# A change to a kernel

A Trainium2 kernel in Tile. Each change is traced through the code before it is run; then its result is given, and at the end why.

## The inputs

From the reference program:

~~~python
D_MODEL = 1024
BATCH = 1
SEQ = 256
DEPTH = 4
N_MIXERS = 3
N_CONV_LAYERS = (DEPTH + 2) // 3
N_LRU_LAYERS = (DEPTH + 1) // 3
N_MLA_LAYERS = DEPTH // 3
CONV_WIDTH = 3
LRU_WIDTH = 1280
LRU_BLOCKS = 10
LRU_BLOCK_W = LRU_WIDTH // LRU_BLOCKS
LRU_CONV_WIDTH = 4
LRU_C = 8.0
MLA_HEADS = 8
Q_LORA_RANK = 384
KV_LORA_RANK = 256
QK_NOPE_DIM = 128
QK_ROPE_DIM = 64
V_HEAD_DIM = 128
ROPE_THETA = 10000.0
Q_BLOCK = 128
D_FF = ((8 * D_MODEL // 3 + 255) // 256) * 256
NORM_EPS = 1e-6
DEPTH_2 = 2
GRID_W = 64
CTX_LEN = 256
N_MIXERS_2 = 2
N_ATT_LAYERS = (DEPTH_2 + 1) // 2
N_MLSTM_LAYERS = DEPTH_2 // 2
ATT_HEADS = 8
ATT_KV_HEADS = 2
ATT_GROUP = ATT_HEADS // ATT_KV_HEADS
ATT_HEAD_DIM = D_MODEL // ATT_HEADS
ROPE_PAIRS_PER_AXIS = ATT_HEAD_DIM // 4
MLSTM_HEADS = 4
MLSTM_V_DIM = D_MODEL // MLSTM_HEADS
MLSTM_QK_DIM = MLSTM_V_DIM // 2
MLSTM_CONV_W = 3
MLSTM_CHUNK = 64
D_FF_2 = 2816
N_MOD = 9
DEEPNORM_ALPHA = (2.0 * DEPTH_2) ** 0.25
LN_EPS = 1e-5
RMS_EPS = 1e-6
def setup_inputs(seed=0):
    out = dict(first_inputs(seed))
    for name, value in second_inputs(seed + 1).items():
        if name != "x":
            out[name + "_2"] = value
    return out
def setup_inputs(seed=0):
    import zlib
    import numpy as np
    out = dict(_drawn_inputs(seed))
    spreads = {}
    factors = {'lru_conv_b': 8.0,
     'lru_gate_a_b': 8.0,
     'lru_gate_x_b': 8.0,
     'mla_q_norm': 8.0,
     'mla_kv_norm': 8.0,
     'mla_qn_norm': 8.0,
     'mla_qr_norm': 8.0,
     'mla_kn_norm': 8.0,
     'mla_kr_norm': 8.0,
     'ctx_2': 5.026,
     'ada_b_2': 6.459,
     'att_q_gain_2': 25.854,
     'att_k_gain_2': 26.404,
     'ml_conv_w_2': 2.725,
     'ml_conv_b_2': 64.0,
     'ml_norm_g_2': 47.738}
    for name, (base, spread) in spreads.items():
        noise = np.random.default_rng([zlib.crc32(name.encode()), seed]).standard_normal(out[name].shape)
        drawn = base * np.exp(spread * noise) if base else spread * noise
        out[name] = __import__('jax').numpy.asarray(drawn.astype(out[name].dtype))
    for name, factor in factors.items():
        out[name] = (out[name] * factor).astype(out[name].dtype)
    return out
~~~

## The kernel

This version passes the check below. Parts that the changes do not touch are left out, as marked.

~~~python
import math
from contextlib import ExitStack, contextmanager
import numpy as np
import concourse.bass as bass
import concourse.tile as tile
from concourse import mybir
F32 = mybir.dt.float32
F32R = mybir.dt.float32r
BF16 = mybir.dt.bfloat16
I32 = mybir.dt.int32
AF = mybir.ActivationFunctionType
ALU = mybir.AluOpType
AX = mybir.AxisListType
P = 128
D = 1024
KD = 8
DFF = 2816
NCH = DFF // P
ALPHA = 4.0 ** 0.25
# ... lines 20 to 50 left out
class K:
    def __init__(self, ctx, tc, A, out, taps):
        self.ctx, self.tc, self.nc, self.A, self.out, self.taps = ctx, tc, tc.nc, A, out, taps
        self.cp = ctx.enter_context(tc.tile_pool(name="cp", bufs=1))
        self.wp = ctx.enter_context(tc.tile_pool(name="wp", bufs=1))
        self.ps = ctx.enter_context(tc.tile_pool(name="ps", bufs=1, space=bass.MemoryType.PSUM))
        dr = ctx.enter_context(tc.tile_pool(name="dr", bufs=1, space=bass.MemoryType.DRAM))
        self.mrow = [[dr.tile([72 * P], F32, name=f"mrow{l}{v}", tag=f"mrow{l}{v}") for v in range(2)] for l in range(2)]
        self.ph = None
        self.blk = None
        self.fill = []
# ... lines 62 to 67 stand in the diff
        with self.tc.tile_pool(name=name, bufs=1) as p:
            self.blk = p
            yield
    @contextmanager
    def phase(self, name):
        with self.tc.tile_pool(name=name, bufs=1) as p:
            old, self.ph = self.ph, p
            self.pool_lo = POOL_LO[name.rstrip("0123_")]
            yield
            self.ph = old
    def t(self, shape, tag, bufs=1, dt=F32):
        return self.ph.tile(shape, dt, name=tag, tag=tag, bufs=bufs)
    def b(self, shape, tag, bufs=1, dt=F32):
        return self.blk.tile(shape, dt, name=tag, tag=tag, bufs=bufs)
    def c(self, shape, tag, bufs=1, dt=F32):
        return self.cp.tile(shape, dt, name=tag, tag=tag, bufs=bufs)
    def mm_bank(self):
# ... lines 85 to 90 stand in the diff
        n = 3 * len(terms)
        i = 0
        for lh, ll, rh, rl in terms:
            for a, b in ((lh, rh), (lh, rl), (ll, rh)):
                ins = self.nc.tensor.matmul(out, a, b, start=(i == 0), stop=(i == n - 1))
                i += 1
        return ins
# ... lines 98 to 100 left out
    def pipeline(self, items, lag):
        depth = max(len(it) for it in items)
        for i in range(len(items) + lag * (depth - 1)):
            for s in range(depth):
                j = i - s * lag
                if 0 <= j < len(items) and s < len(items[j]):
                    items[j][s]()
    def rsqrt(self, src, n, scale, eps, tag):
        nc = self.nc
# ... lines 110 to 116 stand in the diff
        r = raw[:, 0 : views[1] * views[2]].rearrange("p (k c) -> p k c", c=views[2])
        n = views[2] // parts
        for i in range(parts):
            self.nc.sync.dma_start(r[:, :, i * n : (i + 1) * n], views[0][:, :, i * n : (i + 1) * n])
# ... lines 121 to 138 left out
    def b_unit(self, w, c0, parts=1):
        raw = self.load_raw((w[:, c0 : c0 + 256].rearrange("(k p) c -> p k c", p=P), KD, 256), parts)
        return [lambda j=j: self.split_w(raw[:, :, j * P : (j + 1) * P], "b") for j in range(2)]
    def a_unit(self, w, c0):
        raw = self.load_raw((w[:, c0 : c0 + 256].rearrange("(k p) c -> p k c", p=P), KD, 256))
        ts = [self.split_w(raw[:, 4 * j : 4 * j + 4, :], "b") for j in range(2)]
        return lambda k: (ts[k // 4][0][:, k % 4, :], ts[k // 4][1][:, k % 4, :])
    def rows(self, w, r, n, c0=0, c1=D, kind="a"):
        raw = self.load_raw((w[r * P : (r + n) * P, c0:c1].rearrange("(r p) c -> p r c", p=P), n, c1 - c0))
        out = []
        for j in range(n):
            hi, lo = self.split_w(raw[:, j : j + 1, :], kind)
            out.append((hi[:, 0, :], lo[:, 0, :]))
        return out
    def consts(self):
# ... lines 154 to 157 left out
        self.mhalf = self.c([P, 8], "mhalf")
        nc.vector.memset(self.mhalf, -0.5)
        self.ones = self.c([P, P], "ones")
        nc.vector.memset(self.ones, 1.0)
        rows = []
        f = lambda a: a.rearrange("a (k p) -> (a k) p", p=P)
        ff = lambda a: a.rearrange("a b (k p) -> (a b k) p", p=P)
        rows += [("mix_norm", f(A["mix_norm"]), 32), ("conv_w", ff(A["conv_w"]), 48), ("pad0", None, 48)]
        rows += [("lru_conv_w", ff(A["lru_conv_w"]), 40), ("lru_conv_b", f(A["lru_conv_b"]), 10)]
        rows += [("lru_ba", A["lru_gate_a_b"][0], 10), ("lru_bx", A["lru_gate_x_b"][0], 10)]
        rows += [("lam", f(A["lru_lambda"]), 10), ("q_norm", f(A["mla_q_norm"]), 3), ("kv_norm", f(A["mla_kv_norm"]), 2)]
        rows += [("qn", A["mla_qn_norm"], 1), ("kn", A["mla_kn_norm"], 1)]
        rows += [("ml_conv_w", ff(A["ml_conv_w_2"]), 24), ("ml_conv_b", f(A["ml_conv_b_2"]), 8), ("ml_norm_g", f(A["ml_norm_g_2"]), 8)]
        rows += [("ffn_norm", f(A["ffn_norm"]), 32), ("pad1", None, 97)]
        rows += [("ada_b", f(A["ada_b_2"]), 144), ("ln_g", ff(A["ln_g_2"]), 48), ("ln_b", ff(A["ln_b_2"]), 48)]
        rows += [("c", f(A["c_2"]), 8), ("c_ctx", A["c_ctx_2"].rearrange("(k p) -> k p", p=P), 8)]
        assert sum(n for _, _, n in rows) == 640
# ... lines 175 to 177 left out
        st = [stage[:, i] for i in range(5)]
        nc.vector.memset(st[0], 0.0)
        nc.gpsimd.memset(st[2], 0.0)
        off = 0
        later = []
        for name, view, n in rows:
            self.vidx[name] = off
            a = 0
            while a < n:
                i, r = (off + a) // P, (off + a) % P
                m = min(n - a, P - r)
                if view is not None:
                    if i == 0:
                        nc.scalar.dma_start(st[i][r : r + m, :], view[a : a + m, :])
                    else:
                        later.append((st[i][r : r + m, :], view[a : a + m, :]))
# ... lines 194 to 197 left out
        def finish(i):
            tr = self.tr_bank()
            nc.tensor.transpose(tr[:, 0:P], st[i], self.ident)
            nc.vector.tensor_copy(self.vecs[:, i * P : (i + 1) * P], tr[:, 0:P])
        finish(0)
        self.load_vecs = lambda: [nc.gpsimd.dma_start(a, b) for a, b in later]
        self.late = lambda: [finish(i) for i in (1, 2, 3, 4)]
    def vec(self, name, j=0, n=1):
# ... lines 206 to 212 stand in the diff
        for k2 in range(KD // 2):
            tr = self.tr_bank().rearrange("p (a n) -> p a n", a=2)
            for kk in range(2):
# ... lines 216 to 218 left out
            for kk in range(2):
                k = 2 * k2 + kk
                g = gain(k)
                hi = xh[:, k, 0:256]
                nc.scalar.activation(hi, tr[:, kk, :], AF.Copy, scale=g)
                nc.vector.scalar_tensor_tensor(xl[:, k, 0:256], tr[:, kk, :], g, hi.bitcast(F32), ALU.mult, ALU.subtract)
        return xh, xl
# ... lines 226 to 234 left out
        tr = self.tr_bank()
# ... lines 236 to 242 left out
    def down(self, hid, wts, tiles, evac, bank=None):
        for t in tiles:
            for f in range(2):
                dn = (bank or self.dn_bank)()
                self.mm3(
                    dn,
                    [
                        (h[0][:, t * P : (t + 1) * P], h[1][:, t * P : (t + 1) * P],
                         w[0][:, f * 512 : (f + 1) * 512], w[1][:, f * 512 : (f + 1) * 512])
                        for h, w in zip(hid, wts)
                    ],
                )
                evac(t, f, dn)
    def down_last(self, hid, wts):
        tf = [(t, f) for t in range(2) for f in range(2)]
        banks = [self.mm_bank() for _ in tf]
        for c, (h, w) in enumerate(zip(hid, wts)):
            for (t, f), bank in zip(tf, banks):
                ts, fs = slice(t * P, (t + 1) * P), slice(f * 512, (f + 1) * 512)
                for i, (a, b) in enumerate(((0, 0), (0, 1), (1, 0))):
# ... lines 263 to 270 left out
    def hid_tiles(self, bufs=4):
        return self.t([P, 512], "hh", bufs=bufs, dt=F32R), self.t([P, 512], "hl", bufs=bufs, dt=F32R)
    def run_fill(self, n):
        for i in range(n):
            if self.fill:
                load, go = self.fill.pop(0)
# ... lines 277 to 279 left out
    def proj_b(self, outs, blocks, xt, c0, c1):
        xh, xl = xt
        for k in range(KD):
            for out, (wh, wl) in zip(outs, blocks):
                for i, (a, b) in enumerate(((wh, xh), (wh, xl), (wl, xh))):
                    ins = self.nc.tensor.matmul(
                        out, a[:, k, :], b[:, k, c0:c1], start=(k == 0 and i == 0), stop=(k == KD - 1 and i == 2)
                    )
        return ins
    def ffn1(self, l, ctx=None):
        nc, A = self.nc, self.A
        wgu, wdn = A["ffn_w_gu"][l], A["ffn_w_down"][l]
        with self.phase(f"ffn{l}"):
            xh, xl = self.to_xt(self.res, lambda k: self.vec("ffn_norm", l * 8 + k))
            rs = self.rms_stats(self.res)
            pend = None
            for c0 in range(0, DFF, 512):
                n = min(512, DFF - c0)
                kt = 1024 // n
                banks = [[self.mm_bank()[:, 0:n] for _ in range(2)] for _ in range(2)]
                for kr in range(0, KD, 2 * kt):
# ... lines 301 to 306 left out
                    for ks in (0, kt):
                        for i in range(2):
                            wh, wl = self.split_w(raws[i][:, ks : ks + kt, :], "b")
                            for t in range(2):
                                ts = slice(t * P, (t + 1) * P)
                                for kk in range(kt):
                                    k = kr + ks + kk
                                    for p, (a, b) in enumerate(((xh, wh), (xh, wl), (xl, wh))):
                                        nc.tensor.matmul(
                                            banks[i][t], a[:, k, ts], b[:, kk, :],
                                            start=(k == 0 and p == 0), stop=(k == KD - 1 and p == 2),
                                        )
                wts = []
# ... lines 320 to 330 left out
                hids = []
                for b2 in range(n // 256):
# ... lines 333 to 339 left out
                    hh, hl = self.hid_tiles()
# ... lines 341 to 344 left out
                pend = (hids, wts)
# ... lines 346 to 361 left out
    def conv_layer(self, l, j):
        nc, A = self.nc, self.A
        w, wo = A["conv_w_in"][j], A["conv_w_out"][j]
        tap = lambda i, f: self.vec("conv_w", (j * 3 + i) * 8 + f)
        with self.phase(f"conv{j}"):
# ... lines 367 to 373 left out
            pend = None
            for g in range(KD // 2):
                units = [self.b_unit(w, s * D + g * 256, 2 if l == g == 0 and s == 1 else 1) for s in (1, 2, 0)]
                hh, hl = self.hid_tiles()
                wts = None
                if g == 0:
                    bk = [self.mm_bank() for _ in range(4)]
                    first = [[bk[0][:, 0:256], bk[2][:, 0:256], bk[2][:, 256:512]], [bk[1][:, 0:256], bk[3][:, 0:256], bk[3][:, 256:512]]]
# ... lines 382 to 385 left out
                for jj in range(2):
                    f = 2 * g + jj
                    if g == 0:
                        outs = first[jj]
                    else:
                        ch, bb = self.mm_bank(), self.mm_bank()
                        outs = [ch[:, 0:256], ch[:, 256:512], bb[:, 0:256]]
# ... lines 393 to 407 left out
                    if jj == 0:
                        wts = self.rows(wo, 2 * g, 2)
                    if pend and jj == 1:
                        self.down(*pend, (0, 1), self.add_res)
                pend = ([(hh[:, i * 256 : (i + 1) * 256], hl[:, i * 256 : (i + 1) * 256]) for i in range(2)], wts)
# ... lines 413 to 450 left out
    def lru_layer(self, l):
        nc, A = self.nc, self.A
        w, wo = A["lru_w_in"][0], A["lru_w_out"][0]
        W = 1280
        tap = lambda i, f: self.vec("lru_conv_w", i * 10 + f)
        with self.phase("lru"):
# ... lines 457 to 464 left out
            def gates(g):
# ... lines 466 to 481 left out
            for g in range(5):
# ... lines 483 to 485 left out
                if g == 0:
                    bank2 = self.mm_bank()
                    outs = [bank[:, 0:256], bank2[:, 0:256]]
                    self.proj_b(outs, [b() for b in blocks], xt, 0, 256)
                else:
                    outs = [bank[:, 0:256], bank[:, 256:512]]
# ... lines 492 to 503 left out
            pend = []
            for g in range(5):
# ... lines 506 to 524 left out
                hh, hl = self.hid_tiles()
                self.hilo(hh, hl, gate.rearrange("p a n -> p (a n)"))
                wts = self.rows(wo, 2 * g, 2)
# ... lines 528 to 575 left out
    def rope64(self, x, t, n, bufs=2):
# ... lines 577 to 590 left out
    def mla_layer(self, l):
        nc, A = self.nc, self.A
        wd, wq, wkv, wo = A["mla_w_down"][0], A["mla_w_uq"][0], A["mla_w_ukv"][0], A["mla_w_o"][0]
        sc = 1.0 / math.sqrt(192.0)
        i128, i64 = 128.0**-0.5, 64.0**-0.5
        with self.phase("mla"):
            xh, xl = self.to_xt(self.res, lambda k: self.vec("mix_norm", l * 8 + k))
# ... lines 598 to 653 left out
            def kv_item(q4, hp, t):
                ts = slice(t * P, (t + 1) * P)
                h0 = q4 * 4 + hp * 2
                st = {}
                def s0():
                    if q4 not in wkvs:
                        wkvs[q4] = self.rows(wkv, 0, 2, q4 * 1024, (q4 + 1) * 1024)
                    wts = wkvs[q4]
                    bank = self.mm_bank()
                    cw = slice(hp * 512, (hp + 1) * 512)
                    self.mm3(bank, [(ch[:, 3 + k, ts], cl[:, 3 + k, ts], wts[k][0][:, cw], wts[k][1][:, cw]) for k in range(2)])
# ... lines 665 to 674 left out
                    st["kn"] = kn
                def s1():
                    tr = self.tr_bank()
                    for i in range(2):
                        nc.tensor.transpose(tr[:, i * P : (i + 1) * P], st["kn"][:, i, :], self.ident)
# ... lines 680 to 683 left out
            def q_item(q4, hp, t):
                ts = slice(t * P, (t + 1) * P)
                h0 = q4 * 4 + hp * 2
                st = {}
                def s0():
                    if q4 not in wqs:
                        wqs[q4] = []
                        for k in range(3):
                            wqs[q4] += self.rows(wq, k, 1, q4 * 768, (q4 + 1) * 768)
                    wts = wqs[q4]
                    bank = self.mm_bank()[:, 0:384]
                    cw = slice(hp * 384, (hp + 1) * 384)
                    self.mm3(bank, [(ch[:, k, ts], cl[:, k, ts], wts[k][0][:, cw], wts[k][1][:, cw]) for k in range(3)])
# ... lines 697 to 712 left out
                    st["qn"], st["ro"] = qn, self.rope64(qr, t, 2, 3)
                def s1():
                    tr = self.tr_bank()
                    for i in range(2):
                        nc.tensor.transpose(tr[:, i * P : (i + 1) * P], st["qn"][:, i, :], self.ident)
                    nc.tensor.transpose(tr[:, 256:384], st["ro"].rearrange("p a b -> p (a b)"), self.ident)
# ... lines 719 to 723 left out
            def attend(h):
                hp = slice((h % 2) * 64, (h % 2) * 64 + 64)
                st = {}
                def s0():
                    for t in range(2):
                        n = (t + 1) * P
                        ts = slice(t * P, (t + 1) * P)
                        s = self.mm_bank()[:, 0:n]
                        nc.tensor.matmul(s, QT[:, h, ts], KT[:, h, 0:n], start=True, stop=False)
                        nc.tensor.matmul(s, QR[hp, h // 2, ts], krt[hp, 0:n], start=False, stop=True)
                        p = self.t([P, 256], "p", bufs=6)
                        if t:
                            nc.scalar.copy(p[:, 0:P], s[:, 0:P])
                        nc.vector.tensor_tensor(p[:, t * P : n], s[:, t * P : n], mask, ALU.add)
                        nb = self.t([P, 1], "nb", bufs=4)
                        nc.vector.tensor_reduce(nb, p[:, 0:n], AX.X, ALU.max)
                        nc.vector.tensor_scalar(nb, nb, -sc, None, ALU.mult)
                        sm = self.t([P, 1], "sm", bufs=4)
                        nc.scalar.activation(p[:, 0:n], p[:, 0:n], AF.Exp, bias=nb, scale=sc, accum_out=sm)
                        nc.vector.reciprocal(sm, sm)
                        nc.vector.tensor_scalar(p[:, 0:n], p[:, 0:n], sm, None, ALU.mult)
                        st[t] = p
                def s1():
                    pt = self.t([P, 2, 256], "pt", bufs=2)
                    for t in range(2):
                        n = (t + 1) * P
                        tr = self.tr_bank()
                        for kt in range(t + 1):
                            nc.tensor.transpose(tr[:, kt * P : (kt + 1) * P], st[t][:, kt * P : (kt + 1) * P], self.ident)
                        nc.scalar.copy(pt[:, 0 : t + 1, t * P : (t + 1) * P], tr[:, 0:n].rearrange("p (a b) -> p a b", b=P))
                    st["pt"] = pt
                def s2():
                    pt = st["pt"]
                    o = self.dn_bank()[:, 0:256]
                    nc.tensor.matmul(o, V[0][:, h, :], pt[:, 0, :], start=True, stop=False)
                    nc.tensor.matmul(o[:, P:256], V[1][:, h, :], pt[:, 1, P:256], start=False, stop=True)
                    self.hilo(oh[:, h, :], ol[:, h, :], o)
                return [s0, s1, s2]
            def out_item(g):
                def s0():
                    wts = self.rows(wo, 2 * g, 2)
                    self.down([(oh[:, 2 * g + i, :], ol[:, 2 * g + i, :]) for i in range(2)], wts, (0, 1), self.add_res)
                return [s0]
            unit(448, 64)
            unit(256, 0)
            rkv = norms((1, 2))
            unit(0, 0)
            kq = self.c([P, 2, KD, 256], "xh")
            oo = self.c([P, 2, KD, 256], "xl", dt=F32R)
            KT, QT, oh, ol = kq[:, 0], kq[:, 1], oo[:, 0], oo[:, 1]
            c_xt((3, 4))
            norms((0,))
            k_rope(rkv)
            q4t = [(q4, hp, t) for q4 in range(2) for hp in range(2) for t in range(2)]
            kv = [kv_item(*a) for a in q4t]
            qi = [q_item(*a) for a in q4t]
            at = [attend(h) for h in range(8)]
            first = kv[3][0]
            def third():
                first()
                c_xt((0, 1, 2))
            kv[3][0] = third
            items = kv[0:4] + qi[0:4]
            items += [kv[4], at[0], kv[5], kv[6], at[1], kv[7], qi[4], at[2], qi[5], qi[6], at[3], qi[7]]
            items += [at[4], out_item(0), at[5], out_item(1), at[6], at[7]]
            self.pipeline(items, 2)
            for g in (2, 3):
                out_item(g)[0]()
# ... lines 792 to 801 left out
    def ada_finish(self, l):
        nc = self.nc
        fold = self.fold.rearrange("p a b -> p (a b)")
        rows = self.c([P, 2, 512], "adaacc")
        for v in range(2):
# ... lines 807 to 817 left out
            row = rows[:, v, 0:P]
            nc.vector.tensor_copy(row[0:nk], tr[0:nk, 0:P])
            nc.sync.dma_start(self.mrow[l][v][0 : nk * P].rearrange("(k p) -> k p", p=P), row[0:nk])
    def ada_unit(self, l, u):
# ... lines 822 to 824 left out
        st = {}
# ... lines 826 to 831 left out
        def step(q):
# ... lines 833 to 838 left out
            def go(raw):
                if q == 0:
                    st["acc"] = self.c([P, 2, 512], "adaacc")
                acc = st["acc"]
                for k in range(2):
                    for v in range(both):
# ... lines 845 to 847 left out
                        elif v == 0:
# ... lines 849 to 855 left out
        return [step(q) for q in range(4)]
# ... lines 857 to 860 left out
    def ln_rows(self, l, i, factor):
        g = self.b([P, D], "lng")
        b = self.b([P, D], "lnb")
        self.bc_row(g, self.A["ln_g_2"][l, i], D)
        self.bc_row(b, self.A["ln_b_2"][l, i], D)
        if factor != 1.0:
            self.nc.scalar.mul(g, g, factor)
            self.nc.scalar.mul(b, b, factor)
        return g, b
    def ln_stats(self, t):
        nc = self.nc
        z = self.res[t]
        st = self.c([P, 2, 6], "bst", bufs=2)
        for f in range(2):
            nc.vector.bn_stats(st[:, f, :], z[:, f * 512 : (f + 1) * 512])
        mv = self.c([P, 2], "mv", bufs=2)
        nc.vector.bn_aggr(mv, st.rearrange("p a b -> p (a b)"))
        return mv, self.rsqrt(mv[:, 1:2], 1, 1.0, 1e-5, "lnr")
# ... lines 879 to 886 stand in the diff
        nc.vector.tensor_scalar(a, self.mod[l][:, v, ms * 8 : ms * 8 + 8], 1.0, None, ALU.add)
        if ln is None:
            return a, self.mod[l][:, v, msh * 8 : msh * 8 + 8]
        b = self.c([P, 8], f"modb{v}", bufs=2)
        o = (ln[0] * 3 + ln[1]) * 8
# ... lines 892 to 896 left out
    def mod_xt(self, xt, v, a, b, src=None, pool=None):
        nc = self.nc
        xh, xl = xt
        src = src or self.res[2 * v : 2 * v + 2]
        cols = slice(v * 256, (v + 1) * 256)
        for k2 in range(KD // 2):
# ... lines 903 to 917 left out
            self.hilo(xh[:, ks, cols], xl[:, ks, cols], xm)
    def residual(self, v, ln):
        nc = self.nc
        for t in (2 * v, 2 * v + 1):
            if ln is None:
                nc.scalar.mul(self.res[t], self.res[t], ALPHA)
# ... lines 924 to 929 stand in the diff
            fs = slice(f * 512, (f + 1) * 512)
            tmp = self.t([P, 516], "gtmp", bufs=3)[:, 0:512]
            nc.vector.tensor_tensor(tmp, dn, gates[t // 2][:, fs], ALU.mult)
            e = nc.vector if fast else nc.gpsimd
            e.tensor_tensor(self.res[t][:, fs], self.res[t][:, fs], tmp, ALU.add)
        return evac
    def finish(self, downs, nv, l, ln, ms, msh, nres):
        rows = self.ln_rows(*ln, ALPHA)
# ... lines 938 to 949 stand in the diff
            self.residual(0, rows)
            if nres == 2:
                self.residual(1, rows)
        return xt, late
    def ffn2(self, l, i, mg, xt, late, order, after):
        nc, A = self.nc, self.A
        wi, wo = A["ffn_w_in_2"][l, i], A["ffn_w_out_2"][l, i]
# ... lines 957 to 963 stand in the diff
            nc.scalar.activation(sl, ga[:, 0:N], AF.Silu)
            nc.vector.scalar_tensor_tensor(hd, sl, 0.5, up[:, 0:N], ALU.mult, ALU.mult)
            self.hilo(hh[:, 0:N], hl[:, 0:N], hd)
        pend = None
        with self.phase(f"ffn_{l}{i}"):
            for g in range(NCH // 2):
                c = 2 * g
                gu = self.b_unit(wi, c * P), self.b_unit(wi, DFF + c * P)
                hids, wts = [], None
                if g == 0:
                    ws = [gu[i][j]() for j in range(2) for i in range(2)]
                    banks = [self.mm_bank() for _ in range(4)]
                    for i_, v in enumerate(order):
# ... lines 977 to 980 left out
                    for j in range(2):
                        hids.append(self.hid_tiles())
                        elementwise(banks[2 * j], banks[2 * j + 1], *hids[j])
                    wts = self.rows(wo, c, 2)
                    self.gates = [self.gate_bc(l, mg, v) for v in range(nv)]
                    evac, fast = self.add_gated(self.gates), self.add_gated(self.gates, True)
                else:
                    for j in range(2):
                        bank = [self.mm_bank() for _ in range(2)]
                        for i_ in range(2):
                            self.proj_b([bank[i_][:, 0:N]], [gu[i_][j]()], xt, 0, N)
# ... lines 992 to 998 stand in the diff
                    self.stop_ahead = g == 8
                    self.run_fill(4)
# ... lines 1001 to 1010 stand in the diff
        w, wo = A["att_w_in_2"][0], A["att_w_out_2"][0]
        i128 = 128.0**-0.5
        xh, xl = xt
        with self.phase("att"):
# ... lines 1015 to 1024 left out
            def proj_item(u, t, pre=None):
                ts = slice(t * P, (t + 1) * P)
                st = {}
                def s0():
# ... lines 1029 to 1032 left out
                    bank = self.mm_bank()[:, 0:256]
                    self.mm3(bank, [(xh[:, k, ts], xl[:, k, ts], *units[u](k)) for k in range(KD)])
# ... lines 1035 to 1057 left out
                    st["qs"] = qs
                def s1():
                    dst = KT if u == 4 else QT[:, 2 * u : 2 * u + 2, :]
                    tr = self.tr_bank()
                    for i in range(2):
                        nc.tensor.transpose(tr[:, i * P : (i + 1) * P], st["qs"][:, i * P : (i + 1) * P], self.ident)
                    nc.scalar.copy(dst[:, :, ts], tr[:, 0:256].rearrange("p (a b) -> p a b", b=P))
                return [s0] if u == 5 else [s0, s1]
            ot = []
            pts = {}
            def attend(g, t, hh):
# ... lines 1069 to 1071 left out
                h = 4 * g + hh
                st = {}
                def s0():
                    s = self.mm_bank()[:, 0:n]
                    nc.tensor.matmul(s, QT[:, h, t * P : (t + 1) * P], KT[:, g, k0:512], start=True, stop=True)
                    nb = self.t([P, 1], "nb", bufs=4)
                    nc.vector.tensor_reduce(nb, s, AX.X, ALU.max)
                    nc.vector.tensor_scalar(nb, nb, -i128, None, ALU.mult)
                    p = self.t([P, 516], "gtmp", bufs=3)[:, 0:n]
                    sm = self.t([P, 1], "sm", bufs=4)
                    nc.scalar.activation(p, s, AF.Exp, bias=nb, scale=i128, accum_out=sm)
                    nc.vector.reciprocal(sm, sm)
                    nc.vector.tensor_scalar(p, p, sm, None, ALU.mult)
                    st["p"] = p
                def s1():
                    if hh == 0:
                        pts[g, t] = [self.b([P, D], n_).rearrange("p (a n) -> p a n", a=2) for n_ in ("lng", "lnb")[: nk // 2]]
                    tr = self.tr_bank()
                    for kt in range(nk):
                        nc.tensor.transpose(tr[:, kt * P : (kt + 1) * P], st["p"][:, kt * P : (kt + 1) * P], self.ident)
                    for i in range(nk // 2):
                        src = tr[:, i * 256 : (i + 1) * 256].rearrange("p (a b) -> p a b", b=P)
                        dst = pts[g, t][i][:, :, hh * P : (hh + 1) * P]
# ... lines 1095 to 1098 left out
                def s2():
                    if not ot:
                        ot.extend(self.xt())
                    oh, ol = ot
                    o = self.dn_bank()
# ... lines 1104 to 1107 left out
                        )
                    ts = slice(t * P, (t + 1) * P)
                    self.hilo(
                        oh[:, 4 * g : 4 * g + 4, ts], ol[:, 4 * g : 4 * g + 4, ts], o.rearrange("p (a b) -> p a b", b=P)
# ... lines 1112 to 1124 stand in the diff
            items += [proj_item(u, t) for u in range(4) for t in range(4)]
            self.pipeline(items, 2)
            self.gates = [self.gate_bc(0, 5, v) for v in range(2)]
            items = [attend(0, t, hh) for t in range(4) for hh in range(4)]
            outs = [out_item(g, t) for g in range(2) for t in range(4)]
            rest = [attend(1, t, hh) for t in range(4) for hh in range(4)]
            for i, it in enumerate(rest):
                items.append(it)
# ... lines 1133 to 1143 stand in the diff
        w, wo = A["ml_w_in_2"][0], A["ml_w_out_2"][0]
        i128 = 128.0**-0.5
        xh, xl = xt
        ones, ident = self.ones, self.ident
        KO = (0, 2, 3, 1)
        with self.phase("mlstm"):
# ... lines 1150 to 1154 left out
            graw = self.t([P, KD, 16], "graw")
# ... lines 1156 to 1161 left out
            def qk_block(f, blocks):
                ns = 1 if f < 4 else 2
                N = 256 * ns
                bank = self.mm_bank()
# ... lines 1166 to 1185 left out
            def gates_mm():
# ... lines 1187 to 1189 left out
                gps = self.mm_bank()
# ... lines 1191 to 1207 left out
            def cumsums():
# ... lines 1209 to 1214 left out
                for (t, d), terms in plan.items():
                    for i, (m, src) in enumerate(terms):
# ... lines 1217 to 1220 left out
                for d in range(2):
                    for i, src in enumerate((2, 3)):
# ... lines 1223 to 1231 left out
            def maxima_rows():
                out = []
                for d in range(2):
                    tr = self.tr_bank()
                    order = (0, 1, 2, 3) if d == 0 else (1, 0, 2, 3)
                    for i, t in enumerate(order):
# ... lines 1238 to 1244 left out
                    out.append(rt)
# ... lines 1246 to 1264 left out
            def v_proj(h):
                V = self.t([P, 4, 256], "V", bufs=2)
                wk = self.a_unit(w, 1024 + h * 256)
                for t in range(4):
                    ts = slice(t * P, (t + 1) * P)
                    bank = self.mm_bank()[:, 0:256]
                    self.mm3(bank, [(xh[:, k, ts], xl[:, k, ts], *wk(k)) for k in range(KD)])
                    nc.scalar.copy(V[:, t, :], bank)
                Vs[h] = V
            def o_proj(h):
                O = self.t([P, 2, 256], "O", bufs=2)
                wk = self.a_unit(w, 2048 + h * 256)
                for t in range(2):
                    ts = slice(t * P, (t + 1) * P)
                    bank = self.mm_bank()[:, 0:256]
                    self.mm3(bank, [(xh[:, k, ts], xl[:, k, ts], *wk(k)) for k in range(KD)])
                    nc.scalar.activation(O[:, t, :], bank, AF.Tanh, scale=0.5)
                Os[h] = O
            def weights(h):
                rb = []
                for d in range(2):
                    bank = self.mm_bank()
                    for i, kt in enumerate(KO):
                        nc.tensor.matmul(
                            bank[:, i * P : (i + 1) * P], R[:, kt, d, h : h + 1].broadcast_to([P, P]), ident, start=True, stop=True
                        )
                    rb.append(bank)
                whs = self.c([P, 2, 512], "adaacc")
                for t in range(2):
                    s = self.dn_bank()
                    nc.tensor.matmul(s, QT[:, h, t * P : (t + 1) * P], kts[h // 2][:, h % 2, :], start=True, stop=True)
                    den = self.t([P, 2], "den", bufs=2)
                    dg = slice(0, P) if t == 0 else slice(384, 512)
                    df, dh = 1 - t, t
                    rest = slice(P, 512) if t == 0 else slice(0, 384)
                    half = slice(0, 384) if t == 0 else slice(P, 512)
                    sw = []
                    for d in (df, dh):
                        if d == df:
                            W, allc, cols = self.t([P, 512], "wf", bufs=2), slice(0, 512), rest
                        else:
                            W, allc, cols = whs[:, t, 0:384], half, slice(P, 384)
                        o = allc.start
                        at = lambda c: W[:, c.start - o : c.stop - o]
                        nc.vector.tensor_tensor(at(dg), rb[d][:, dg], mask[:, d, :], ALU.add)
                        b = nm[:, t, d, h : h + 1]
                        nc.scalar.activation(at(cols), rb[d][:, cols], AF.Exp, bias=b)
                        nc.scalar.activation(at(dg), at(dg), AF.Exp, bias=b)
                        nc.vector.scalar_tensor_tensor(
                            W, s[:, allc], i128, W, ALU.mult, ALU.mult, accum_out=den[:, d : d + 1]
                        )
                        sw.append(W)
                    nd = self.t([P, 2], "nd", bufs=2)
                    nc.vector.tensor_scalar(nd, den, -1.0, None, ALU.mult)
                    nc.vector.tensor_tensor(den, den, nd, ALU.max)
                    nc.vector.tensor_tensor(den, den, em[:, t, :, h], ALU.max)
                    nc.vector.reciprocal(den, den)
                    pm = sw[0]
                    nc.vector.tensor_scalar(pm, pm, den[:, df : df + 1], None, ALU.mult)
                    nc.vector.scalar_tensor_tensor(
                        pm[:, half], sw[1], den[:, dh : dh + 1], pm[:, half], ALU.mult, ALU.add
                    )
                    PM[h, t] = pm
            PT = {}
            def turn(h):
                for t in range(2):
                    tr = self.tr_bank()
                    for kt in range(4):
                        nc.tensor.transpose(tr[:, kt * P : (kt + 1) * P], PM[h, t][:, kt * P : (kt + 1) * P], ident)
                    pt = self.t([P, 516], "gtmp", bufs=3)[:, 0:512]
                    nc.scalar.copy(pt, tr)
                    PT[t] = pt
            def read(h):
                for t in range(2):
                    hb = self.mm_bank()[:, 0:256]
                    for i, kt in enumerate(KO):
                        nc.tensor.matmul(hb, PT[t][:, i * P : (i + 1) * P], Vs[h][:, kt, :], start=(i == 0), stop=(i == 3))
                    st = self.t([P, 6], "hst", bufs=2)
                    nc.vector.bn_stats(st, hb)
                    mv = self.t([P, 2], "hmv", bufs=2)
                    nc.vector.bn_aggr(mv, st)
                    r = self.rsqrt(mv[:, 1:2], 1, 4.0, 4e-5, "hlr")
                    y = Y[t][:, h * 256 : (h + 1) * 256]
                    nc.vector.tensor_scalar(y, hb, mv[:, 0:1], r, ALU.subtract, ALU.mult)
                    nc.vector.scalar_tensor_tensor(y, Os[h][:, t, :], 1.0, y, ALU.add, ALU.mult)
            hids = {}
            def y_xt(h):
                hh, hl = self.hid_tiles(2)
                tr = self.tr_bank().rearrange("p (a n) -> p a n", a=2)
                for kk in range(2):
                    k = 2 * h + kk
                    for t in range(2):
                        nc.tensor.transpose(tr[:, kk, t * P : (t + 1) * P], Y[t][:, k * P : (k + 1) * P], ident)
                for kk in range(2):
                    g = self.vec("ml_norm_g", 2 * h + kk)
                    ks = slice(kk * 256, (kk + 1) * 256)
                    nc.scalar.activation(hh[:, ks], tr[:, kk, :], AF.Copy, scale=g)
                    nc.vector.scalar_tensor_tensor(hl[:, ks], tr[:, kk, :], g, hh[:, ks].bitcast(F32), ALU.mult, ALU.subtract)
                hids[h] = [(hh[:, i * 256 : (i + 1) * 256], hl[:, i * 256 : (i + 1) * 256]) for i in range(2)]
            outw = {}
            def out(h, tiles):
                if h not in outw:
                    outw[h] = self.rows(wo, 2 * h, 2)
                self.down(hids[h], outw[h], tiles, self.add_gated(self.gates, h == 3))
            units = {u: self.b_unit(w, u * 256) for u in (0, 1)}
            for f in range(4):
                qk_block(f, units[f // 2])
            late()
            gsb = gates_mm()
            units = {u: self.b_unit(w, u * 256) for u in (2, 3)}
# ... lines 1375 to 1378 left out
            cumsums()
            qk_block(7, units[3])
            rts = maxima_rows()
            v_proj(0)
            maxima_cols(rts)
            o_proj(0)
            self.gates = [self.gate_bc(1, 5, 0)]
            for h in range(4):
                weights(h)
                if h < 3:
                    v_proj(h + 1)
                else:
                    out(1, (0, 1))
                turn(h)
                if h < 3:
                    o_proj(h + 1)
                if h == 3:
                    y_xt(2)
                read(h)
                if h == 1:
                    y_xt(0)
                elif h == 2:
                    out(0, (0, 1))
                    y_xt(1)
                elif h == 3:
                    out(2, (0, 1))
                    y_xt(3)
            return after([lambda t=t: out(3, (t,)) for t in range(2)])
    def tap(self, name, tiles):
        if self.taps and name in self.taps:
            for i, t in enumerate(tiles):
                self.nc.sync.dma_start(self.taps[name][i * P : (i + 1) * P, :], self.res[t])
    def run(self):
        nc, A = self.nc, self.A
        first = []
        def ctx_xt():
# ... lines 1415 to 1417 left out
            first.append(self.xt())
            self.mod_xt(first[0], 1, *self.mod_vectors(0, 1, 0, 1), src=src, pool=self.ph)
        with self.block("b1"):
# ... lines 1421 to 1423 left out
            for l in range(4):
                if l in (0, 3):
                    self.conv_layer(l, l // 3)
                elif l == 1:
# ... lines 1428 to 1434 left out
        xt = first[0]
        with self.block("b2"):
# ... lines 1437 to 1451 left out
            self.ffn2(1, 1, 8, xt, late, (0,), self.last)
    def last(self, downs):
        nc = self.nc
        g, b = self.ln_rows(1, 2, 1.0)
        for t in range(2):
            downs[t]()
            z = self.res[t]
            mv, r = self.ln_stats(t)
            o = self.t([P, D], "out", bufs=2)
            for f in range(2):
                fs = slice(f * 512, (f + 1) * 512)
                nc.vector.scalar_tensor_tensor(o[:, fs], z[:, fs], mv[:, 0:1], g[:, fs], ALU.subtract, ALU.mult)
                nc.vector.scalar_tensor_tensor(o[:, fs], o[:, fs], r, b[:, fs], ALU.mult, ALU.add)
                nc.sync.dma_start(self.out[0, t * P : (t + 1) * P, fs], o[:, fs])
def build(tc, A, out, taps=None):
    with ExitStack() as ctx:
# ... lines 1468 to 1476 left out
def kernel(**inputs):
# ... lines 1478 to 1483 left out
    for name, a in host.items():
        arrays[f"in_{name}"] = a
        A[name] = nc.dram_tensor(f"in_{name}", a.shape, mybir.dt.from_np(a.dtype), kind="ExternalInput").ap()
# ... lines 1487 to 1491 left out
~~~

## The check

Each version is built for the chip and then run in the instruction-level simulator with its race detector on. The run must end, and the outputs must be finite and agree with the reference within bounds. A version can fail by a data race, a semaphore race, a deadlock, NaN or inf, wrong values, a read of memory that it has not written, or a refusal by the build. The simulator fills memory that was never written with NaN and refuses most reads of bytes that still belong to an earlier tile. Tile gives a tile its slot at its first write; tiles of one tag take their slots in the order in which the code first writes them, while other ready work may be reordered; a deadlock over slots is found when the kernel is built.

## Change 1, to the kernel above

~~~diff
--- before.py
+++ after.py
@@ -62,6 +62,8 @@
         self.ahead = None
         self.stop_ahead = False
         self.nlo = 0
+        self.x_t = None
+        self.turn = 0
         self.pool_lo = 4
     @contextmanager
     def block(self, name):
@@ -85,6 +87,9 @@
         return self.ps.tile([P, 512], F32, name="mm", tag="mm", bufs=4)
     def dn_bank(self):
         return self.ps.tile([P, 512], F32, name="dn", tag="dn", bufs=2)
+    def any_bank(self):
+        self.turn = (self.turn + 1) % 3
+        return self.dn_bank() if self.turn == 0 else self.mm_bank()
     def tr_bank(self):
         return self.ps.tile([P, 512], F32, name="tr", tag="tr", bufs=2)
     def mm3(self, out, terms):
@@ -110,7 +115,7 @@
         m = self.c([P, n], tag + "_m", bufs=2)
         nc.vector.tensor_scalar(m, src, scale, eps, ALU.mult, ALU.add)
         r = self.c([P, n], tag + "_r", bufs=2)
-        nc.gpsimd.tensor_tensor(r, m, self.mhalf[:, 0:n], ALU.pow)
+        self.last_pow = nc.gpsimd.tensor_tensor(r, m, self.mhalf[:, 0:n], ALU.pow)
         return r
     def load_raw(self, views, parts=1):
         raw = self.wp.tile([P, 2048], F32, name="raw", tag="raw", bufs=3)
@@ -206,7 +211,9 @@
         o = self.vidx[name] + j
         return self.vecs[:, o : o + n]
     def xt(self):
-        return self.c([P, KD, 512], "xh", dt=F32R), self.c([P, KD, 512], "xl", dt=F32R)
+        if not self.x_t:
+            self.x_t = self.c([P, KD, 512], "xh", dt=F32R), self.c([P, KD, 512], "xl", dt=F32R)
+        return self.x_t
     def to_xt(self, src, gain):
         nc = self.nc
         xh, xl = self.xt()
@@ -879,8 +886,9 @@
     def norm_tile(self, t):
         mv, r = self.ln_stats(t)
         nb = self.c([P, 1], "lnb", bufs=2)
-        self.nc.vector.tensor_scalar(nb, mv[:, 0:1], r, -1.0, ALU.mult, ALU.mult)
+        ins = self.nc.vector.tensor_scalar(nb, mv[:, 0:1], r, -1.0, ALU.mult, ALU.mult)
         self.nc.scalar.activation(self.res[t], self.res[t], AF.Identity, bias=nb, scale=r)
+        return ins, self.last_pow
     def mod_vectors(self, l, ms, msh, v, ln=None):
         nc = self.nc
         a = self.c([P, 8], f"moda{v}", bufs=2)
@@ -924,6 +932,12 @@
             else:
                 nc.gpsimd.tensor_tensor(self.res[t], self.res[t], ln[0], ALU.mult)
                 nc.gpsimd.tensor_tensor(self.res[t], self.res[t], ln[1], ALU.add)
+    @contextmanager
+    def behind(self, chain):
+        with ExitStack() as st:
+            for i in chain:
+                st.enter_context(self.tc.issue_after(i.ins))
+            yield
     def add_gated(self, gates, fast=False):
         nc = self.nc
         def evac(t, f, dn):
@@ -938,12 +952,13 @@
         xt = self.xt()
         for t in range(2):
             downs[t]()
-            self.norm_tile(t)
+            chain = self.norm_tile(t)
         a = [self.mod_vectors(l, ms, msh, v, ln) for v in range(nv)]
         self.mod_xt(xt, 0, *a[0])
-        for t in range(2, 2 * nv):
-            downs[t]()
-            self.norm_tile(t)
+        if True:
+            for t in range(2, 2 * nv):
+                downs[t]()
+                self.norm_tile(t)
         def late():
             if nv == 2:
                 self.mod_xt(xt, 1, *a[1])
@@ -957,7 +972,6 @@
         nv = len(order)
         N = 256 * nv
         tiles = tuple(range(2 * nv))
-        held = 2 if nv == 2 else 1
         def elementwise(ga, up, hh, hl):
             sl = self.t([P, 512], "sl", bufs=2)[:, 0:N]
             hd = self.t([P, 512], "hd", bufs=2)[:, 0:N]
@@ -992,7 +1006,8 @@
                         hids.append(self.hid_tiles())
                         elementwise(*bank, *hids[j])
                         if j == 0:
-                            self.down(*pend, tiles[:held] if g == 10 else tiles, evac)
+                            if g < 10:
+                                self.down(*pend, tiles, evac)
                             wts = self.rows(wo, c, 2)
                 prev, pend = pend, (hids, wts)
                 if g < 9:
@@ -1001,10 +1016,7 @@
                 elif g == 9 and (l, i) == (0, 1):
                     self.ada_finish(1)
             def last(t):
-                e = fast if t == 1 or nv == 1 else evac
-                if t >= held:
-                    self.down(*prev, (t,), e, self.mm_bank)
-                self.down(*pend, (t,), e, self.mm_bank)
+                self.down(prev[0] + pend[0], prev[1] + pend[1], (t,), fast if t < 2 else evac, self.any_bank)
             return after([lambda t=t: last(t) for t in tiles])
     def att_layer(self, xt, late, after):
         nc, A = self.nc, self.A
@@ -1112,13 +1124,13 @@
                     )
                 return [s0, s1, s2] if hh == 3 else [s0, s1]
             wts = {}
-            def out_item(g, t, bank=None):
+            def out_item(g, t):
                 def s0():
                     if g not in wts:
                         wts[g] = self.rows(wo, 2 * g, 2)
                     oh, ol = ot
                     hids = [(oh[:, 2 * g + j, :], ol[:, 2 * g + j, :]) for j in range(2)]
-                    self.down(hids, wts[g], (t,), self.add_gated(self.gates, g == 3 and t == 1), bank)
+                    self.down(hids, wts[g], (t,), self.add_gated(self.gates))
                 return [s0]
             items = [proj_item(4, 0), proj_item(4, 1), proj_item(5, 0), proj_item(5, 1)]
             items += [proj_item(4, 2, late), proj_item(4, 3), proj_item(5, 2), proj_item(5, 3)]
@@ -1133,11 +1145,12 @@
                 if i >= 6 and outs:
                     items.append(outs.pop(0))
             self.pipeline(items + outs, 2)
-            for t in range(2):
-                out_item(2, t)[0]()
             def last(t):
-                for g in (2, 3) if t >= 2 else (3,):
-                    out_item(g, t, self.mm_bank)[0]()
+                for g in (2, 3):
+                    if g not in wts:
+                        wts[g] = self.rows(wo, 2 * g, 2)
+                hids = [(ot[0][:, 4 + j, :], ot[1][:, 4 + j, :]) for j in range(4)]
+                self.down(hids, wts[2] + wts[3], (t,), self.add_gated(self.gates, t < 2), self.any_bank)
             return after([lambda t=t: last(t) for t in range(4)])
     def mlstm_layer(self, xt, late, after):
         nc, A = self.nc, self.A
~~~

### Trace

1. The diff, hunk by hunk.
 - `__init__`: adds `self.x_t = None` and `self.turn = 0`.
 - `any_bank`: rotates over PSUM tags "mm" (4 banks) and "dn" (2 banks).
 - `rsqrt`: keeps the `pow` instruction in `self.last_pow`.
 - `xt()`: caches one pair of tiles of tags "xh" and "xl", each `[P, KD, 512]`, pool `cp`, bufs=1.
 - `norm_tile`: returns two instructions.
 - `behind`: a new context manager around `issue_after`.
 - `finish`: binds `chain` and adds an `if True:` block.
 - `ffn2`: drops `held`, skips the down product at g == 10, and has `last(t)` sum prev and pend in one group.
 - `out_item`: loses `bank`.
 - `att_layer.last`: merges groups 2 and 3 into one product of four terms; the two early `out_item(2, t)` calls go.

2. Small hunks. `self.turn` runs 1, 2, 0, so two "mm" banks are followed by one "dn" bank. Both are `[P, 512]` F32, one 2 KiB bank each, so an output of 512 columns fits. `last_pow` is assigned in `rsqrt`, and `norm_tile` reaches `rsqrt` through `ln_stats` before reading it. `behind` has no caller in the printed lines, and `chain` is only bound. `if True:` changes nothing.

3. `ffn2`, by hand. g runs 0 to 10 (NCH = 22). At g = 9, j = 0, `pend` holds g = 8 and `down(*pend, tiles, evac)` consumes it. At the end of that trip `prev` is g = 8 and `pend` is g = 9. At g = 10 the new condition `if g < 10` skips the product and `wts` is loaded. Then `prev, pend = pend, (hids, wts)` gives prev = g 9 and pend = g 10. Is a chunk lost or counted twice? `last(t)` runs `prev[0] + pend[0]` with `prev[1] + pend[1]` for every t, so 9 and 10 are counted once each. Live hidden tiles: two of g = 9 and two of g = 10 against `bufs=4`. The earlier version also held prev and pend together into `last`. This closes.

4. The merged product. `mm3` gets 4 terms, n = 12, with start at i = 0 and stop at i = 11, in one bank. It is a plain accumulation group, legal by the Trainium skill's PSUM page, which wants only the first matmul to clear the bits. `add_gated` then multiplies the whole sum by the gate; gating is linear, so the value is that of two gated halves. `fast` picks VectorE for an SBUF add, which is legal.

5. `att_layer.last`. `wts[2]` and `wts[3]` are filled at t = 0 by the `if g not in wts` guard, two rows each. `4 + j` for j in 0..3 gives heads 4..7, which groups 2 and 3 covered before. Heads 4..7 are written by `oh[:, 4 * g : 4 * g + 4, ts]` with g = 1, inside the pipeline that precedes `last`. This closes.

6. `xt()` in block b2. `ot.extend(self.xt())` now returns the same pair as the input `xt`. Is the input overwritten while still needed? The projections stand in the first `self.pipeline(items, 2)`; the writes to `ot` come in the second, and Tile orders write after read on one tile. In `finish`, `mod_xt(xt, 0, ...)` writes columns 0:256 after `downs[0]` and `downs[1]`; `downs[2]` and `downs[3]` read `t * P : (t + 1) * P` for t = 2, 3, that is columns 256:512. These are disjoint, and `late()` writes columns 256:512 afterwards. In b2 the sharing closes.

7. `xt()` in block b1. Are there other tiles of tags "xh" and "xl"? Yes, in `mla_layer`: `kq = self.c([P, 2, KD, 256], "xh")` and `oo = self.c([P, 2, KD, 256], "xl", dt=F32R)`. `c()` passes `bufs=1` and the same pool `cp`. Size per partition: 2·8·256·4 = 16384 bytes, the same as 8·512·4. So one slot per tag serves two tiles: the cached one and the MLA one.

8. Order of accesses for tag "xh". `to_xt` does `xh, xl = self.xt()`. By the time MLA itself runs `to_xt` at its head, X = `self.x_t` exists and holds the slot. Later in MLA `KT, QT` are views of `kq`, and their writers need the slot X holds. A slot passes on when X is released, and the release depends on all accessors of X.

9. Does X have accessors after `kq`? In the old code each `xt()` call made a fresh tile, so X's last reader was inside MLA (`c_xt` and the projections), and `kq` could follow. Now the only assignments to `x_t` are the initial None and the cached pair; no added line clears it. The run goes on with `for l in range(4)` and `if l in (0, 3): self.conv_layer(l, l // 3)`. The head of `conv_layer` is left out, but `first.append(self.xt())` with `mod_xt(first[0], 1, ...)` and `xt = first[0]` for all of block b2 are printed. So X is read by `ffn2`, `att_layer` and `mlstm_layer`, far behind MLA. `ffn1`'s printed `to_xt(self.res, ...)` is another user.

10. Is this really a cycle, rather than a delay? `kq`'s first write waits for X's release. X's release waits for X's last access, for example the `proj_b` reads of `xt` in `ffn2(1, 1, ...)`. Those need `self.res`, which passes through MLA's `out_item` → `self.down(... oh ...)` → `add_res`, and `oh` is `oo[:, 0]`, which waits for X's "xl" slot. The attention scores likewise read `KT` and `QT`. So MLA waits for the end of the kernel, and the end of the kernel waits for MLA. No reordering of ready work breaks this, since the path is through data.

11. Could it instead be a read of another tile's bytes? That would require `kq` to receive the slot while X still has pending accessors. Releases depend on every accessor, so the slot is not given away early; the scheduler stalls while the kernel is built.

12. Weighing. The ffn, attention and bank changes close. The cached pair against `kq` and `oo` under the same tags with one buffer fails on every schedule, and before any simulation. The forecast is a deadlock over the slots of "xh" and "xl" found by the build. A stale-tile refusal is the less likely second form.

Verdict before the run: it deadlocks (chance of passing: 4 in 100).

### Result

The version deadlocked.

~~~text
DeadlockException: Deadlock detected!
Tile xh_6213 (needed by I-6340, InstActivation from kernel.py::687) is waiting for a slot of tag 'xh' (without tag= or offset=, a tile's tag is its name) of pool 'cp' (bufs=1); all of that tag's slots are held by xh_99.
Tile tr_6439 (needed by I-6440, InstMatmult from kernel.py::686) is waiting for a slot of tag 'tr' (without tag= or offset=, a tile's tag is its name) of pool 'ps' (bufs=2); all of that tag's slots are held by tr_6337, tr_6376.
Tile raw_7270 (needed by I-7271, InstDMACopy from kernel.py::125) is waiting for a slot of tag 'raw' (without tag= or offset=, a tile's tag is its name) of pool 'wp' (bufs=3); all of that tag's slots are held by raw_6761, raw_7040, raw_7130.
Tile ah_6763 (needed by I-6765, InstTensorCopy from kernel.py::139) is waiting for a slot of tag 'ah' (without tag= or offset=, a tile's tag is its name) of pool 'wp' (bufs=4); all of that tag's slots are held by ah_6566, ah_6572, ah_6747, ah_6755.
Tile qn_6546 (needed by I-6550, InstTensorScalarPtr from kernel.py::719) is waiting for a slot of tag 'qn' (without tag= or offset=, a tile's tag is its name) of pool 'mla' (bufs=3); all of that tag's slots are held by qn_6427, qn_6466, qn_6505.
Tile ro2_6552 (needed by I-6554, InstTensorTensor from kernel.py::588) is waiting for a slot of tag 'ro2' (without tag= or offset=, a tile's tag is its name) of pool 'mla' (bufs=3); all of that tag's slots are held by ro2_6433, ro2_6472, ro2_6511.
If the tiles on a line above must be live at the same time, raise bufs= for their tag or give some of them another tag.
  line 1501, in kernel: with tile.TileContext(nc, schedule_with_timeline_sim=True) as tc:
~~~

## Trying a fix

Steps 7 to 10 found it: `xh_6213` is `kq`, and the single slot of tag 'xh' in pool 'cp' stays with `xh_99`, the cached tile. The 'tr', 'raw', 'ah', 'qn' and 'ro2' lines are the queue behind it. The cache has to end before `kq` and `oo`.

~~~diff
--- before.py
+++ after.py
@@ -776,4 +776,5 @@
             rkv = norms((1, 2))
             unit(0, 0)
+            self.x_t = None
             kq = self.c([P, 2, KD, 256], "xh")
             oo = self.c([P, 2, KD, 256], "xl", dt=F32R)
~~~

The old pair keeps only users up to the projections of `mla_layer`, through its local `xh` and `xl`, so `kq` and `oo` can take both slots. The next `xt()` makes a fresh pair behind them, which later layers share. No space is added. The four 'ah' tiles of the merged products fit `bufs=4`. The risk is another tile of tag 'xh' or 'xl' in left-out later code, or a fault that the first one hid; both look small. Chance of passing: 87 in 100.

The patched version passed the check.

The run confirms that clearing the cache before `kq` cures the fault for the check; the patched version was not run on a chip. The rest of the change stays, and the cost is one more pair of tiles in the same slots, with no space added. Passing in one run with everything else does not prove the merged products alone. The forecast's word on later code that is left out was a guess. Its claim that the old pair has no user after the projections of `mla_layer` also rests on left-out lines; the pass shows only that no later user of that pair closes such a cycle.

## Why change 1 failed

The deciding rule comes from Tile's release step: a slot is freed only after all accessors of its tile, and a tile that needs the slot waits at its first write until then. Before the change, each `xt()` call made a new pair, so the pair that `mla_layer` read ended with its readers there, and `kq` and `oo` could follow.

On a chip. The build stops while the instructions are being ordered, so no program exists and nothing reaches a chip.

The trace in hindsight. Steps 7, 8 and 10 decided it, and the sizes in step 7 recount: 2·8·256·4 = 8·512·4 = 16384 bytes.

Step 9 comes to the right end, but its words "for all of block b2" are loose. In the earlier kernel `finish` already rebound `xt = self.xt()` to a new tile; what prolongs X is that such later calls return the cached pair. It also admits that the head of `conv_layer` is left out. It names `c_xt` as a reader of X, but the body of `c_xt` is left out too, and its printed calls stand after the line that makes `kq`, so that reading is not supported by the printed code.

The result settles the doubt in step 11: the build stopped with a deadlock. That failing run did not test steps 3 to 6. The patched version keeps those hunks and passed with them, but as a whole, not one by one.

To carry over. When a change caches a tile that used to be made anew per call, look for every other tile of the same tag and pool. Where `bufs` gives too few slots to hold them together with the cached tile, check whether the cached tile has an accessor that depends on one of them.
